# A change to a kernel

A Trainium2 kernel in Tile for eight cores. Each change is traced through the code before it is run; then its result is given, and at the end why.

## The inputs

From the reference program:

~~~python
D_MODEL = 1024
BATCH = 1
SEQ = 1024
DEPTH = 2
N_MIXERS = 2
HEAD_DIM = 64
N_HEADS = D_MODEL // HEAD_DIM
Q_BLOCK = 128
CONV_WIDTH = 31
CONV_INNER = D_MODEL
FFN_DIM = 2816
FFN_CONV_WIDTH = 3
EPS = 1e-6
N_A = (DEPTH + 1) // 2
N_B = DEPTH // 2
kernel_name = "fox_conformer_convffn_hybrid"
_drawn_inputs = setup_float32
def setup_float32(seed: int = 0) -> dict:
    key = jax.random.key(0)
    ks = iter(jax.random.split(key, 32))
    D, H, C, F = D_MODEL, N_HEADS, CONV_INNER, FFN_DIM
    out_scale = (2 * DEPTH) ** -0.5
    def nrm(shape, scale):
        return jax.random.normal(next(ks), shape, jnp.float32) * scale
    def gain(shape):
        return 1.0 + nrm(shape, 0.02)
    x = jax.random.normal(next(ks), (BATCH, SEQ, D), jnp.float32)
    fg_base = jnp.linspace(0.0, 4.0, H, dtype=jnp.float32)
    return {
        "x": x,
        "fox_norm_g": gain((N_A, D)),
        "fox_w_in": nrm((N_A, D, 3 * D + H), D ** -0.5),
        "fox_b_f": fg_base[None, :] + nrm((N_A, H), 0.1),
        "fox_q_g": gain((N_A, H, HEAD_DIM)),
        "fox_k_g": gain((N_A, H, HEAD_DIM)),
        "fox_w_o": nrm((N_A, D, D), D ** -0.5 * out_scale),
        "conv_norm_g": gain((N_B, D)),
        "conv_w_pw1": nrm((N_B, D, 2 * C), D ** -0.5),
        "conv_b_pw1": nrm((N_B, 2 * C), 0.02),
        "conv_w_dw": nrm((N_B, CONV_WIDTH, C), CONV_WIDTH ** -0.5),
        "conv_b_dw": nrm((N_B, C), 0.02),
        "conv_ln_g": gain((N_B, C)),
        "conv_w_pw2": nrm((N_B, C, D), C ** -0.5 * out_scale),
        "conv_b_pw2": nrm((N_B, D), 0.02),
        "ffn_norm_g": gain((DEPTH, D)),
        "ffn_w_up": nrm((DEPTH, D, 2 * F), D ** -0.5),
        "ffn_w_dw": nrm((DEPTH, FFN_CONV_WIDTH, 2 * F), FFN_CONV_WIDTH ** -0.5),
        "ffn_b_dw": nrm((DEPTH, 2 * F), 0.02),
        "ffn_w_down": nrm((DEPTH, F, D), F ** -0.5 * out_scale),
    }
def setup_float32(seed=0):
    import zlib
    import numpy as np
    out = dict(_drawn_inputs(seed))
    spreads = {}
    factors = {'fox_norm_g': 7.938,
     'fox_q_g': 8.0,
     'fox_k_g': 8.0,
     'conv_norm_g': 42.18,
     'conv_b_pw1': 40.837,
     'conv_b_dw': 38.148,
     'conv_ln_g': 62.578,
     'conv_b_pw2': 22.042,
     'ffn_norm_g': 4.776,
     'ffn_b_dw': 5.086}
    for name, (base, spread) in spreads.items():
        noise = np.random.default_rng([zlib.crc32(name.encode()), seed]).standard_normal(out[name].shape)
        drawn = base * np.exp(spread * noise) if base else spread * noise
        out[name] = __import__('jax').numpy.asarray(drawn.astype(out[name].dtype))
    for name, factor in factors.items():
        out[name] = (out[name] * factor).astype(out[name].dtype)
    return out
def setup_inputs():
    return {k: jnp.asarray(v).astype(jnp.bfloat16) for k, v in setup_float32(0).items()}
~~~

## The kernel

This version passes the check below. Parts that the changes do not touch are left out, as marked.

~~~python
from concourse import mybir
import concourse.bass as bass
from concourse.masks import make_identity, make_upper_triangular, make_causal_mask
D = mybir.dt
BF = D.bfloat16
F = D.float32
FR = D.float32r
A = mybir.ActivationFunctionType
O = mybir.AluOpType
X = mybir.AxisListType.X
EPS = 1e-6
ALL = [list(range(8))]
AX = ("core_a", "core_b", "hbm")
CW = (128, 128, 96)
def input_shard_spec():
    return {
# ... lines 17 to 20 left out
        "conv_b_dw": (None, AX),
    }
def kernel(tc, ins, outs):
    nc = tc.nc
    pe, dve, act, pool, sp = nc.tensor, nc.vector, nc.scalar, nc.gpsimd, nc.sync
    x = ins["x"][0]
# ... lines 27 to 33 stand in the diff
        idb = per.tile([128, 128], BF, name="idb")
        make_identity(nc, idb[:])
        idf = per.tile([128, 128], F, name="idf")
        make_identity(nc, idf[:])
        idr = per.tile([128, 128], FR, name="idr")
        dve.tensor_copy(idr[:], idf[:])
        onesf = per.tile([128, 128], F, name="onesf")
        dve.memset(onesf[:], 1.0)
        onesr = per.tile([128, 128], FR, name="onesr")
        dve.tensor_copy(onesr[:], onesf[:])
        onesb = per.tile([128, 1], BF, name="onesb")
        dve.memset(onesb[:], 1.0)
        mhalf = per.tile([128, 8], F, name="mhalf")
        dve.memset(mhalf[:], -0.5)
        mask = per.tile([128, 128], BF, name="mask")
        make_causal_mask(nc, mask[:], -1e30)
        trif = per.tile([128, 128], F, name="trif")
        make_upper_triangular(nc, trif[:], 1.0)
        trir = per.tile([128, 128], FR, name="trir")
# ... lines 53 to 97 stand in the diff
                             in_=ins["ffn_w_dw"][l].rearrange("k (g n) -> k g n", g=2)[:, :, bass.ds(pid * 352, 352)])
# ... lines 99 to 123 stand in the diff
            dve.tensor_copy(gT[:], tp[:, 0, 0:8])
            W = p1.tile([128, 8, 386], FR, name="W")
            for k in range(8):
                if k % 2:
                    act.activation(W[:, k, :], win[:, k, :], A.Copy, scale=gT[:, k:k + 1])
# ... lines 129 to 133 left out
            pg = ps.tile([128, 512], F, name="pg", tag="sm", bufs=4)
            pe.matmul(pg[:, 0:130], lhsT=onesf[0:1, :], rhs=rowf[:, 0:130], start=True, stop=True)
            gg = p1.tile([128, 130], F, name="gg")
            dve.tensor_copy(gg[:], pg[:, 0:130])
            QT = p1.tile([66, 2, 1024], FR, name="QT")
# ... lines 139 to 150 stand in the diff
                t = ps.tile([128, 8, 128], BF, name="tp", tag="sm", bufs=4)
                for k in range(8):
                    pe.transpose(t[:, k, :], xb[j][:, k * 128:(k + 1) * 128], idb[:])
                xt = p1.tile([128, 8, 128], FR, name="xT", bufs=2)
                dve.tensor_copy(xt[:], t[:])
                xT[j] = xt
                jk = p1.tile([128, 1024], BF, name="jk", bufs=2)
                s = p1.tile([128, 1], F, name="ssx", bufs=3)
                act.activation(jk[:], xb[j][:], A.Square, accum_out=s[:])
                ssx[j] = s
            def sBC(j):
# ... lines 162 to 185 stand in the diff
                    pe.transpose(t[0:66, h * 128:h * 128 + 128], qs[j % 2][:, h, :], idf[:])
                act.copy(QT[:, :, j * 128:(j + 1) * 128], t[0:66, 0:256].rearrange("p (h t) -> p h t", h=2))
            def chain(g):
                f_ = fl[:, g * 4:g * 4 + 4, :]
                nm = p1.tile([128, 4, 2], F, name="nm", bufs=2)
                na = p1.tile([128, 4, 2], F, name="na", bufs=2)
                L = p1.tile([128, 4, 2], F, name="L", bufs=2)
                dve.tensor_scalar(nm[:], f_, 0.0, None, O.min)
                dve.scalar_tensor_tensor(na[:], nm[:], 2.0, f_, O.mult, O.subtract)
# ... lines 195 to 226 stand in the diff
                for c0 in range(0, n, 512):
                    c1 = min(n, c0 + 512)
                    last = c1 == n
                    pe.matmul(S[:, c0:c1], lhsT=QT[:, h, i * 128:(i + 1) * 128], rhs=KT[:, h, c0:c1],
                              start=True, stop=not last, skip_group_check=True)
                pe.matmul(S[:, n - 128:n], lhsT=idb[:], rhs=mask[:], start=False, stop=True, skip_group_check=True)
# ... lines 233 to 239 stand in the diff
                P, m = st.pop((i, h))
                t = ps.tile([128, 8, 128], BF, name="pt", tag="sm", bufs=4)
                for k in range(i + 1):
                    pe.transpose(t[:, k, :], P[:, k * 128:(k + 1) * 128], idb[:])
                PT = p1.tile([128, 8, 128], BF, name="PT", bufs=3)
                dve.tensor_copy(PT[:, 0:i + 1, :], t[:, 0:i + 1, :])
                st[i, h] = (PT, m)
            def aV(i, h):
                PT, m = st.pop((i, h))
                t = ps.tile([128, 512], F, name="pv", tag="sm", bufs=4)
                for k in range(i + 1):
                    pe.matmul(t[:, 0:64], lhsT=PT[:, k, :], rhs=vS[:, k, h * 64:h * 64 + 64],
                              start=(k == 0), stop=(k == i))
                rs = p1.tile([128, 1], F, name="rs", bufs=3)
                dve.reciprocal(rs[:], m[:, 1:2])
                if h == 0:
                    ob[i] = p1.tile([128, 128], BF, name="ob", bufs=2)
                act.activation(ob[i][:, h * 64:h * 64 + 64], t[:, 0:64], A.Copy, scale=rs[:])
                if h == 1:
# ... lines 259 to 264 stand in the diff
                    sA(j + 1)
                sBC(j)
                if j >= 1:
                    sD(j - 1)
                if j == 4:
                    chain(0)
# ... lines 271 to 316 stand in the diff
                with tc.collective(replica_groups=ALL, shared_outs=[dst], sems=1) as cc:
                    inc = cc.remote_dma_broadcast_einops(dst, src, remote_sem=cc.sems[0],
# ... lines 319 to 329 stand in the diff
                pr = bank("pr")
                pe.matmul(pr[:, 0:128], lhsT=onesr[:], rhs=dg[:], start=True, stop=True)
                return pr
            def resid_ag(produce, res, gcol):
                hx = [p2.tile([128, 8, 2, 128], BF, name=f"hx{c}", bufs=1) for c in range(4)]
                Rg = p2.tile([128, 8, 128], F, name="Rg", bufs=1)
                xn = p2.tile([128, 8, 128], F, name="xn", bufs=2)
                sqs = []
                with tc.collective(replica_groups=ALL, shared_outs=[h[:] for h in hx] + [Rg[:]], sems=5) as cc:
                    for c in range(4):
# ... lines 340 to 344 left out
                        for m in range(2):
                            act.activation(xg[:, m, :], xn[:, 2 * c + m, :], A.Copy,
                                           scale=V1T[:, gcol + 2 * c + m:gcol + 2 * c + m + 1])
                        inc = cc.remote_dma_broadcast_einops(hx[c][:].rearrange("p r m t -> p r (m t)"),
                                                             xg[:].rearrange("p m t -> p (m t)"),
                                                             remote_sem=cc.sems[c], repeat="R p f -> S p R f")
                        sq = p2.tile([128, 2, 128], BF, name="sqx", bufs=4)
                        act.activation(sq[:], n_, A.Square)
                        sqs += [sq[:, 0, :], sq[:, 1, :]]
                    pr = rstd_bcast(sqs)
                    rs = p2.tile([128, 128], F, name="rsn", bufs=2)
                    dve.tensor_copy(rs[:], pr[:, 0:128])
                    cc.remote_dma_broadcast_einops(Rg[:], rs[:], remote_sem=cc.sems[4], repeat="R p f -> S p R f")
                    for c in range(4):
                        cc.wait_inc(cc.sems[c], inc, acquire=[hx[c][:]])
                    cc.wait_inc(cc.sems[4], inc, acquire=[Rg[:]])
                return xn, hx, Rg
            def proj_T(w, a):
                def produce(c):
                    b = bank("po")
                    for m in range(2):
                        mm = 2 * c + m
                        for r in range(8):
                            pe.matmul(b[:, m * 128:(m + 1) * 128], lhsT=w[:, r, mm * 128:(mm + 1) * 128],
                                      rhs=a[:, r, :], start=(r == 0 and m == 0), stop=(r == 7),
# ... lines 370 to 385 stand in the diff
                        ac = p2.tile([128, 8, 128], BF, name="ac", bufs=2)
                        if c == 2:
                            dve.memset(ac[96:128], 0.0)
                        us = [p2.tile([128, 1026], F, name=f"u{g}", bufs=2) for g in range(2)]
                        for g in range(2):
                            dve.memset(us[g][0:w_, 0:2], 0.0)
                        for t in range(2):
                            cv = []
                            for g in range(2):
                                u = us[g]
                                o = 2 + t * 512
                                fw = F2T[0:w_, 2 * l + g, c, :]
                                dve.tensor_tensor(u[0:w_, o:o + 512].rearrange("p (r t) -> p r t", r=4),
                                                  bk[t][g][0:w_, :].rearrange("p (r t) -> p r t", r=4),
# ... lines 400 to 412 stand in the diff
                            cc.wait_inc(cc.sems[0], inc, acquire=[aA[0][:]])
                            cc.wait_inc(cc.sems[1], inc, acquire=[aA[1][:]])
                    cc.wait_inc(cc.sems[2], inc, acquire=[aA[2][:]])
                return aA
            def down_T(wd, aA):
                bs = [bank("pd") for _ in range(4)]
# ... lines 419 to 424 left out
                def produce(c4):
                    for mi in range(2):
                        m = 2 * c4 + mi
                        for r in range(8):
                            pe.matmul(bs[c4][:, mi * 128:(mi + 1) * 128],
                                      lhsT=wd[2][0:96, r, m * 128:(m + 1) * 128], rhs=aA[2][0:96, r, :],
                                      start=False, stop=(r == 7), skip_group_check=True)
                    return bs[c4]
                return produce
# ... lines 434 to 492 stand in the diff
            bs = [bank("pf") for _ in range(2)]
            for m in range(8):
                pe.matmul(bs[m // 4][:, (m % 4) * 128:(m % 4 + 1) * 128], lhsT=x3r[:, m, :], rhs=idr[:],
                          start=(m % 4 == 0), stop=False, skip_group_check=True)
            for c in range(2):
                for r in range(8):
# ... lines 499 to 517 stand in the diff
~~~

## The check

Each version is built for the chip and then run in the instruction-level simulator with its race detector on. The run must end, and the outputs must be finite and agree with the reference within bounds. A version can fail by a data race, a semaphore race, a deadlock, NaN or inf, wrong values, a read of memory that it has not written, or a refusal by the build. The simulator fills memory that was never written with NaN and refuses most reads of bytes that still belong to an earlier tile. Tile gives a tile its slot at its first write; tiles of one tag take their slots in the order in which the code first writes them, while other ready work may be reordered; a deadlock over slots is found when the kernel is built. The race detector takes semaphore waits and drains, with what follows from them, as order. Queue order serves between TensorE's matmuls and transposes, except in the row-tile case below; on another engine it does not order a compute instruction's write after an earlier compute instruction's read, whatever the distance. It also counts as data races, when nothing orders them, two engines on one PSUM bank and 32-partition quadrant, reads included; two matmuls from different row tiles of one tiling mode into one bank and quadrant; and two Pool instructions in which different Q7 cores both read or both write the same 16 partitions, the cores being counted from each operand's start partition. A wait on an engine's compute instruction covers its earlier compute instructions. Most reads of SBUF or PSUM bytes last written under another tensor's name are refused, padding included.

## Change 1, to the kernel above

~~~diff
--- before.py
+++ after.py
@@ -27,7 +27,7 @@
     out = outs[0]
     pid = nc.partition_id()
     def act_table(i):
-        act.add_instruction(mybir.InstLoadActFuncSet(
+        return act.add_instruction(mybir.InstLoadActFuncSet(
             name=nc.get_next_instruction_name(), act_func_set_id=i, ins=[], outs=[]))
     act_table(6)
     with tc.sbuf_pool(name="per", bufs=1) as per, tc.sbuf_pool(name="wts", bufs=1) as wts:
@@ -53,45 +53,80 @@
         dve.tensor_copy(trir[:], trif[:])
         xres = per.tile([128, 8, 128], F, name="xres")
         V1T = per.tile([128, 40], F, name="V1T")
-        V2T = per.tile([128, 34], F, name="V2T")
+        V2T = per.tile([128, 3], F, name="V2T")
+        wq = per.tile([128, 32], F, name="wq")
+        epsc = per.tile([128, 1], F, name="epsc")
+        dve.memset(epsc[:], EPS)
         F2T = per.tile([128, 4, 3, 4], F, name="F2T")
         hb2 = per.tile([128, 1], F, name="hb2")
         oT = per.tile([128, 8, 128], BF, name="oT")
         with tc.sbuf_pool(name="p1", bufs=1, reuse_waits="tile") as p1, \
                 tc.psum_pool(name="ps1", bufs=1, reuse_waits="tile") as ps:
-            xb = []
+            xb = [p1.tile([128, 1024], BF, name=f"xb{j}") for j in range(8)]
             gr = p1.tile([8, 128], BF, name="gr")
-            sp.dma_start(out=gr[:], in_=ins["fox_norm_g"][0].rearrange("(k p) -> k p", p=128))
             win = p1.tile([128, 8, 386], BF, name="win")
+            row = p1.tile([1, 264], BF, name="row")
             wv = ins["fox_w_in"][0].rearrange("(k p) n -> p k n", p=128)
-            for j in range(8):
-                t = p1.tile([128, 1024], BF, name=f"xb{j}")
-                xb.append(t)
-            sp.dma_start(out=xb[0][:], in_=x[0:128, :])
-            for s, (o, n) in enumerate(((0, 128), (1024, 128), (2048, 128))):
-                act.dma_start(out=win[:, :, s * 128:s * 128 + n], in_=wv[:, :, bass.ds(pid * n + o, n)])
-            act.dma_start(out=win[:, :, 384:386], in_=wv[:, :, bass.ds(pid * 2 + 3072, 2)])
-            row = p1.tile([1, 264], BF, name="row")
-            sp.dma_start(out=row[:, 0:128], in_=ins["fox_q_g"][:, :, :].rearrange("a h d -> a (h d)"))
-            sp.dma_start(out=row[:, 128:256], in_=ins["fox_k_g"][:, :, :].rearrange("a h d -> a (h d)"))
-            sp.dma_start(out=row[:, 256:258], in_=ins["fox_b_f"][:, :])
-            for j in range(1, 8):
-                sp.dma_start(out=xb[j][:], in_=x[j * 128:(j + 1) * 128, :])
+            with tc.manual_schedule(engines={mybir.EngineType.SP}):
+                sp.dma_start(out=gr[:], in_=ins["fox_norm_g"][0].rearrange("(k p) -> k p", p=128))
+                sp.dma_start(out=xb[0][:], in_=x[0:128, :])
+                for kh in range(2):
+                    ksl = slice(4 * kh, 4 * kh + 4)
+                    for s in range(3):
+                        e = act if s == 1 else sp
+                        e.dma_start(out=win[:, ksl, s * 128:s * 128 + 128],
+                                    in_=wv[:, ksl, bass.ds(pid * 128 + s * 1024, 128)])
+                act.dma_start(out=win[:, :, 384:386], in_=wv[:, :, bass.ds(pid * 2 + 3072, 2)])
+                sp.dma_start(out=xb[1][:], in_=x[128:256, :])
+                sp.dma_start(out=row[:, 0:128], in_=ins["fox_q_g"][:, :, :].rearrange("a h d -> a (h d)"))
+                sp.dma_start(out=row[:, 128:256], in_=ins["fox_k_g"][:, :, :].rearrange("a h d -> a (h d)"))
+                sp.dma_start(out=row[:, 256:258], in_=ins["fox_b_f"][:, :])
+                for j in range(2, 8):
+                    sp.dma_start(out=xb[j][:], in_=x[j * 128:(j + 1) * 128, :])
             xown = p1.tile([128, 1024], BF, name="xown")
-            sp.dma_start(out=xown[:], in_=x[bass.ds(pid * 128, 128), :])
             wo = wts.tile([128, 8, 1024], BF, name="wo")
             wov = ins["fox_w_o"][0].rearrange("(r p) d -> p r d", p=128)
             for r in range(0, 8, 2):
                 sp.dma_start(out=wo[:, r:r + 2, :], in_=wov[:, r:r + 2, :])
+            def load_up(l, gate=None):
+                t = wts.tile([128, 2, 8, 352], BF, name=f"up{l}", tag="up")
+                if gate is not None:
+                    dve.tensor_copy(t[0:1, :, 0:8:4, 0], gate[0:1, 0:2, 0:2])
+                wu = ins["ffn_w_up"][l].rearrange("(k p) n -> p k n", p=128)
+                for g in range(2):
+                    for k in range(0, 8, 4):
+                        sp.dma_start(out=t[:, g, k:k + 4, :],
+                                     in_=wu[:, k:k + 4, bass.ds(pid * 352 + g * 2816, 352)])
+                return t
+            def load_wd(l, gate=None):
+                ts = []
+                wv_ = ins["ffn_w_down"][l].rearrange("(r c) d -> c r d", r=8)
+                for c in range(3):
+                    t = wts.tile([128, 8, 1024], BF, name=f"wd{l}{c}", tag=f"wd{c}")
+                    if gate is not None:
+                        dve.tensor_copy(t[0:1, 0:8:2, 0], gate[0:1, 0:4, 0])
+                    for r in range(0, 8, 2):
+                        sp.dma_start(out=t[0:CW[c], r:r + 2, :], in_=wv_[c * 128:c * 128 + CW[c], r:r + 2, :])
+                    ts.append(t)
+                return ts
+            up0 = load_up(0)
+            sp.dma_start(out=xown[:], in_=x[bass.ds(pid * 128, 128), :])
             V1 = p1.tile([40, 128], BF, name="V1")
             for s, (nm, l) in enumerate((("ffn_norm_g", 0), ("conv_norm_g", 0), ("ffn_norm_g", 1),
                                          ("conv_ln_g", 0), ("conv_b_pw2", 0))):
                 sp.dma_start(out=V1[s * 8:s * 8 + 8, :], in_=ins[nm][l].rearrange("(k p) -> k p", p=128))
-            V2 = p1.tile([34, 128], BF, name="V2")
-            sp.dma_start(out=V2[0:31, :], in_=ins["conv_w_dw"][0])
-            sp.dma_start(out=V2[31:32, :], in_=ins["conv_b_dw"][:, :])
+            Wr = p1.tile([32, 128], BF, name="Wr")
+            dve.memset(Wr[:], 0.0)
+            dw = ins["conv_w_dw"][0]
+            for q in range(4):
+                sp.dma_start(out=Wr[q * 8 + 1:q * 8 + 8, :].rearrange("a (s c) -> a s c", s=4),
+                             in_=dw[3:31, 32 * q:32 * q + 32].rearrange("(a s) c -> a s c", s=4))
+                sp.dma_start(out=Wr[q * 8:q * 8 + 1, 32:128].rearrange("a (s c) -> a s c", s=3),
+                             in_=dw[0:3, 32 * q:32 * q + 32].rearrange("(a s) c -> a s c", a=1))
+            V2 = p1.tile([3, 128], BF, name="V2")
+            sp.dma_start(out=V2[0:1, :], in_=ins["conv_b_dw"][:, :])
             for g in range(2):
-                sp.dma_start(out=V2[32 + g:33 + g, :], in_=ins["conv_b_pw1"][0:1, bass.ds(pid * 128 + g * 1024, 128)])
+                sp.dma_start(out=V2[1 + g:2 + g, :], in_=ins["conv_b_pw1"][0:1, bass.ds(pid * 128 + g * 1024, 128)])
             F2 = p1.tile([4, 4, 352], BF, name="F2")
             for l in range(2):
                 sp.dma_start(out=F2[0:3, 2 * l:2 * l + 2, :],
@@ -99,25 +134,11 @@
                 for g in range(2):
                     sp.dma_start(out=F2[3:4, 2 * l + g, :],
                                  in_=ins["ffn_b_dw"][l:l + 1, bass.ds(pid * 352 + g * 2816, 352)])
-            def load_up(l):
-                t = wts.tile([128, 2, 8, 352], BF, name=f"up{l}", tag="up")
-                wu = ins["ffn_w_up"][l].rearrange("(k p) n -> p k n", p=128)
-                for g in range(2):
-                    for k in range(0, 8, 4):
-                        sp.dma_start(out=t[:, g, k:k + 4, :],
-                                     in_=wu[:, k:k + 4, bass.ds(pid * 352 + g * 2816, 352)])
-                return t
-            def load_wd(l):
-                ts = []
-                wv_ = ins["ffn_w_down"][l].rearrange("(r c) d -> c r d", r=8)
-                for c in range(3):
-                    t = wts.tile([128, 8, 1024], BF, name=f"wd{l}{c}", tag=f"wd{c}")
-                    for r in range(0, 8, 2):
-                        sp.dma_start(out=t[0:CW[c], r:r + 2, :], in_=wv_[c * 128:c * 128 + CW[c], r:r + 2, :])
-                    ts.append(t)
-                return ts
-            up0 = load_up(0)
             wd0 = load_wd(0)
+            pw1 = wts.tile([128, 2, 8, 128], BF, name="pw1")
+            pwv = ins["conv_w_pw1"][0].rearrange("(k p) n -> p k n", p=128)
+            for g in range(2):
+                sp.dma_start(out=pw1[:, g, :, :], in_=pwv[:, :, bass.ds(pid * 128 + g * 1024, 128)])
             tp = ps.tile([128, 8, 128], BF, name="tp", tag="sm", bufs=4)
             pe.transpose(tp[:, 0, 0:8], gr[:], idb[0:8, 0:8])
             gT = p1.tile([128, 8], F, name="gT")
@@ -139,12 +160,11 @@
             KT = p1.tile([66, 2, 1024], FR, name="KT")
             vS = p1.tile([128, 8, 128], BF, name="vS")
             fl = p1.tile([128, 8, 2], F, name="fl")
-            run = p1.tile([128, 2], F, name="run")
-            dve.memset(run[:], 0.0)
+            hl = p1.tile([128, 8, 2, 2], FR, name="hl")
             qs = [p1.tile([128, 2, 66], F, name=f"qs{j}") for j in range(2)]
             for t in qs:
                 dve.memset(t[:, :, 64:66], 1.0)
-            ks = [p1.tile([128, 2, 66], F, name=f"ks{j}") for j in range(8)]
+            ks = p1.tile([128, 8, 2, 66], F, name="ks")
             xT = {}
             ssx = {}
             def sA(j):
@@ -162,24 +182,27 @@
                 pp = ps.tile([128, 512], F, name="pp", tag="sm", bufs=4)
                 for k in range(8):
                     pe.matmul(pp[:, 0:386], lhsT=xT[j][:, k, :], rhs=W[:, k, :], start=(k == 0), stop=(k == 7))
+                pq = p1.tile([128, 386], F, name="pq", bufs=3)
+                act.copy(pq[:], pp[:, 0:386])
                 sq = p1.tile([128, 4, 64], F, name="sq", bufs=2)
-                act.activation(sq[:].rearrange("p a b -> p (a b)"), pp[:, 0:256], A.Square)
-                pre = p1.tile([128, 6], F, name="pre", bufs=2)
+                sqf = sq[:].rearrange("p a b -> p (a b)")
+                pool.tensor_tensor(sqf, pq[:, 0:256], pq[:, 0:256], O.mult)
+                b1 = p1.tile([128, 1], F, name="b1", bufs=2)
+                pool.tensor_scalar(b1[:], ssx[j][:], EPS / 1024, EPS * EPS, O.mult, O.add)
                 ss4 = p1.tile([128, 4], F, name="ss4", bufs=2)
                 dve.reduce_sum(ss4[:], sq[:], axis=X)
-                pool.tensor_scalar(pre[:, 4:5], ssx[j][:], 1.0 / 1024, EPS, O.mult, O.add)
-                pool.tensor_scalar(pre[:, 5:6], pre[:, 4:5], EPS, None, O.mult)
-                pool.tensor_scalar(pre[:, 0:4], ss4[:], 1.0 / 64, pre[:, 5:6], O.mult, O.add)
                 rr = p1.tile([128, 5], F, name="rr", bufs=2)
-                pool.tensor_tensor(rr[:], pre[:, 0:5], mhalf[:, 0:5], O.pow)
-                q_, k_ = qs[j % 2], ks[j]
+                act.activation(rr[:, 4:5], ssx[j][:], A.Ln, scale=1.0 / 1024, bias=epsc[:])
+                act.activation(rr[:, 0:4], ss4[:], A.Ln, scale=1.0 / 64, bias=b1[:])
+                act.activation(rr[:], rr[:], A.Exp, scale=-0.5)
+                q_ = qs[j % 2]
                 for h in range(2):
-                    dve.scalar_tensor_tensor(q_[:, h, 0:64], pp[:, h * 64:h * 64 + 64], rr[:, h:h + 1],
+                    dve.scalar_tensor_tensor(q_[:, h, 0:64], pq[:, h * 64:h * 64 + 64], rr[:, h:h + 1],
                                              gg[:, h * 64:h * 64 + 64], O.mult, O.mult)
+                dve.scalar_tensor_tensor(fl[:, j, :], pq[:, 384:386], rr[:, 4:5], gg[:, 128:130], O.mult, O.add)
                 for h in range(2):
-                    act.activation(k_[:, h, 0:64], pp[:, 128 + h * 64:192 + h * 64], A.Copy, scale=rr[:, 2 + h:3 + h])
-                act.activation(vS[:, j, :], pp[:, 256:384], A.Copy, scale=rr[:, 4:5])
-                dve.scalar_tensor_tensor(fl[:, j, :], pp[:, 384:386], rr[:, 4:5], gg[:, 128:130], O.mult, O.add)
+                    pool.tensor_scalar(ks[:, j, h, 0:64], pq[:, 128 + h * 64:192 + h * 64], rr[:, 2 + h:3 + h], None, O.mult)
+                pool.tensor_scalar(vS[:, j, :], pq[:, 256:384], rr[:, 4:5], None, O.mult)
             def sD(j):
                 t = ps.tile([128, 512], F, name="tq", tag="sm", bufs=4)
                 for h in range(2):
@@ -195,32 +218,31 @@
                 act.activation(na[:], na[:], A.Exp)
                 act.activation(na[:], na[:], A.Ln, bias=1.0)
                 dve.tensor_tensor(L[:], na[:], nm[:], O.subtract)
-                runs = p1.tile([128, 4, 2], F, name="runs", bufs=2)
-                for j in range(4):
-                    dve.tensor_copy(runs[:, j, :], run[:])
-                    dve.tensor_tensor(run[:], run[:], L[:, j, :], O.add)
-                hl = p1.tile([128, 4, 8], FR, name="hl", bufs=2)
-                for s, src in ((0, L), (2, runs)):
-                    v = src[:].rearrange("p a b -> p (a b)")
-                    dve.tensor_copy(hl[:, s, :], v)
-                    dve.tensor_tensor(hl[:, s + 1, :], v, hl[:, s, :].bitcast(F), O.subtract)
+                g4 = slice(4 * g, 4 * g + 4)
+                dve.tensor_copy(hl[:, g4, 0, :], L[:])
+                dve.tensor_tensor(hl[:, g4, 1, :], L[:], hl[:, g4, 0, :].bitcast(F), O.subtract)
                 pc = ps.tile([128, 512], F, name="pc", tag="sm", bufs=4)
-                pe.matmul(pc[:, 0:16], lhsT=trir[:], rhs=hl[:, 0:2, :].rearrange("p a b -> p (a b)"), start=True, stop=False)
-                pe.matmul(pc[:, 0:16], lhsT=onesr[:], rhs=hl[:, 2:4, :].rearrange("p a b -> p (a b)"), start=False, stop=True)
-                cu = p1.tile([128, 8], F, name="cu", bufs=2)
-                dve.reduce_sum(cu[:], pc[:, 0:16].rearrange("p (s c) -> p c s", s=2), axis=X)
-                cb = p1.tile([128, 8], BF, name="cb", bufs=2)
+                pe.matmul(pc[:, 0:16], lhsT=trir[:], rhs=hl[:, g4].rearrange("p a b c -> p (a b c)"),
+                          start=True, stop=False, skip_group_check=True)
+                prev = list(range(4 * g + 3))
+                for jp in prev:
+                    a0 = max(0, jp + 1 - 4 * g)
+                    pe.matmul(pc[:, 4 * a0:16].rearrange("p (a b) -> p a b", b=4), lhsT=onesr[:],
+                              rhs=hl[:, jp].rearrange("p b c -> p (b c)").unsqueeze(1).to_broadcast([128, 4 - a0, 4]),
+                              start=False, stop=(jp == prev[-1]), skip_group_check=True)
+                cu = p1.tile([128, 4, 2], F, name="cu", bufs=2)
+                dve.reduce_sum(cu[:], pc[:, 0:16].rearrange("p (j s h) -> p j h s", s=2, h=2), axis=X)
+                cb = p1.tile([128, 4, 2], BF, name="cb", bufs=2)
                 dve.tensor_copy(cb[:], cu[:])
-                for j in range(4):
-                    k_ = ks[g * 4 + j]
-                    dve.tensor_copy(k_[:, :, 64], cb[:, 2 * j:2 * j + 2])
-                    dve.tensor_tensor(k_[:, :, 65], cu[:, 2 * j:2 * j + 2], cb[:, 2 * j:2 * j + 2], O.subtract)
+                dve.tensor_copy(ks[:, g4, :, 64], cb[:])
+                dve.tensor_tensor(ks[:, g4, :, 65], cu[:], cb[:], O.subtract)
             def sK(j):
                 t = ps.tile([128, 512], F, name="tk", tag="sm", bufs=4)
                 for h in range(2):
-                    pe.transpose(t[0:66, h * 128:h * 128 + 128], ks[j][:, h, :], idf[:])
+                    pe.transpose(t[0:66, h * 128:h * 128 + 128], ks[:, j, h, :], idf[:])
                 act.copy(KT[:, :, j * 128:(j + 1) * 128], t[0:66, 0:256].rearrange("p (h t) -> p h t", h=2))
             st = {}
+            le = [None]
             def aS(i, h):
                 n = (i + 1) * 128
                 S = ps.tile([128, 1024], F, name="S", tag="big", bufs=2)
@@ -233,7 +255,7 @@
                 m = p1.tile([128, 2], F, name="m", bufs=4)
                 dve.reduce_max(m[:, 0:1], S[:, 0:n], axis=X, negate=True)
                 P = p1.tile([128, 1024], BF, name="P", bufs=3)
-                act.activation(P[:, 0:n], S[:, 0:n], A.Exp, bias=m[:, 0:1], scale=1.0, accum_out=m[:, 1:2])
+                le[0] = act.activation(P[:, 0:n], S[:, 0:n], A.Exp, bias=m[:, 0:1], scale=1.0, accum_out=m[:, 1:2])
                 st[i, h] = (P, m)
             ob = {}
             def aP(i, h):
@@ -259,6 +281,18 @@
                     t2 = ps.tile([128, 8, 128], BF, name="ot", tag="sm", bufs=4)
                     pe.transpose(t2[:, 0, :], ob[i][:], idb[:])
                     dve.tensor_copy(oT[:, i, :], t2[:, 0, :])
+            units = [(i, h) for i in range(8) for h in range(2)]
+            U = len(units)
+            pos = [0]
+            def step():
+                n = pos[0]
+                pos[0] += 1
+                if n < U:
+                    aS(*units[n])
+                if 1 <= n <= U:
+                    aP(*units[n - 1])
+                if n >= 2:
+                    aV(*units[n - 2])
             sA(0)
             for j in range(8):
                 if j < 7:
@@ -271,46 +305,41 @@
                 if j == 5:
                     for jj in range(4):
                         sK(jj)
+                if j >= 5:
+                    for _ in range(3 if j == 7 else 2):
+                        step()
             sD(7)
             chain(1)
-            units = [(i, h) for i in range(8) for h in range(2)]
-            U = len(units)
-            for n in range(U + 2):
-                if n == 8:
-                    for jj in range(4, 8):
-                        sK(jj)
-                if n < U:
-                    aS(*units[n])
-                if 1 <= n <= U:
-                    aP(*units[n - 1])
-                if n >= 2:
-                    aV(*units[n - 2])
+            for jj in range(4, 8):
+                sK(jj)
+            while pos[0] < U + 2:
+                step()
             t = ps.tile([128, 8, 128], BF, name="tv", tag="sm", bufs=4)
             pe.transpose(t[:, 0, 0:40], V1[:], idb[0:40, 0:40])
-            pe.transpose(t[:, 1, 0:34], V2[:], idb[0:34, 0:34])
+            pe.transpose(t[:, 1, 0:3], V2[:], idb[0:3, 0:3])
+            pe.transpose(t[:, 1, 4:36], Wr[:], idb[0:32, 0:32])
             for lg in range(4):
                 for c in range(3):
                     o_ = (lg * 3 + c) * 4
                     pe.transpose(t[0:CW[c], 2, o_:o_ + 4], F2[:, lg, c * 128:c * 128 + CW[c]], idb[0:4, 0:4])
             dve.tensor_copy(V1T[:], t[:, 0, 0:40])
-            dve.tensor_copy(V2T[:], t[:, 1, 0:34])
+            dve.tensor_copy(V2T[:], t[:, 1, 0:3])
+            dve.tensor_copy(wq[:], t[:, 1, 4:36])
             for c in range(3):
                 dve.tensor_copy(F2T[0:CW[c], :, c, :],
                                 t[0:CW[c], 2, 0:48].rearrange("p (a c b) -> p a c b", a=4, c=3)[:, :, c, :])
-            act.activation(hb2[:], V2T[:, 33:34], A.Copy, scale=0.5)
+            act.activation(hb2[:], V2T[:, 2:3], A.Copy, scale=0.5)
             t = ps.tile([128, 8, 128], BF, name="tx", tag="sm", bufs=4)
             for k in range(8):
                 pe.transpose(t[:, k, :], xown[:, k * 128:(k + 1) * 128], idb[:])
             dve.tensor_copy(xres[:], t[:])
-        act_table(18)
+        tl = act_table(18)
+        tc.add_manual_dep(tl.ins, le[0].ins.name,
+                          mybir.DependencyInfo(mybir.DependencyClass.NoSync, mybir.DependencyReason.DATA), reason="table")
         with tc.sbuf_pool(name="p2", bufs=1, reuse_waits="tile") as p2, \
                 tc.psum_pool(name="ps2", bufs=1, reuse_waits="tile") as ps:
             def bank(nm):
                 return ps.tile([128, 512], F, name=nm, tag="b", bufs=8)
-            pw1 = p2.tile([128, 2, 8, 128], BF, name="pw1")
-            pwv = ins["conv_w_pw1"][0].rearrange("(k p) n -> p k n", p=128)
-            for g in range(2):
-                sp.dma_start(out=pw1[:, g, :, :], in_=pwv[:, :, bass.ds(pid * 128 + g * 1024, 128)])
             pw2 = wts.tile([128, 8, 1024], BF, name="pw2", tag="wo")
             pw2v = ins["conv_w_pw2"][0].rearrange("(r p) d -> p r d", p=128)
             def a2a(src, dst):
@@ -319,11 +348,13 @@
                                                          rearrange="R p S f -> S p R f")
                     cc.wait_inc(cc.sems[0], inc, acquire=[dst])
             def rstd_bcast(sqs):
-                pss = bank("pss")
-                for n, s in enumerate(sqs):
-                    pe.matmul(pss[:, 0:1], lhsT=s, rhs=onesb[:], start=(n == 0), stop=(n == 7))
+                if isinstance(sqs, list):
+                    pss = bank("pss")
+                    for n, s in enumerate(sqs):
+                        pe.matmul(pss[:, 0:1], lhsT=s, rhs=onesb[:], start=(n == 0), stop=(n == 7))
+                    sqs = pss[:, 0:1]
                 v = p2.tile([128, 2], F, name="rv", bufs=2)
-                dve.tensor_scalar(v[:, 0:1], pss[:, 0:1], 1.0 / 1024, EPS, O.mult, O.add)
+                dve.tensor_scalar(v[:, 0:1], sqs, 1.0 / 1024, EPS, O.mult, O.add)
                 pool.tensor_tensor(v[:, 1:2], v[:, 0:1], mhalf[:, 0:1], O.pow)
                 dg = p2.tile([128, 128], FR, name="rdg", bufs=2)
                 dve.tensor_scalar(dg[:], idf[:], v[:, 1:2], None, O.mult)
@@ -370,16 +401,33 @@
                                       skip_group_check=True)
                     return b
                 return produce
+            def proj_H(w, a):
+                bs = [bank("po") for _ in range(4)]
+                def mm(m, r, start):
+                    pe.matmul(bs[m // 2][:, (m % 2) * 128:(m % 2 + 1) * 128], lhsT=w[:, r, m * 128:(m + 1) * 128],
+                              rhs=a[:, r, :], start=start, stop=(r == 7), skip_group_check=True)
+                for r in range(4):
+                    for m in range(8):
+                        mm(m, r, r == 0 and m % 2 == 0)
+                def produce(c):
+                    for m in (2 * c, 2 * c + 1):
+                        for r in range(4, 8):
+                            mm(m, r, False)
+                    return bs[c]
+                return produce
             def ffn_up(l, up, hx, Rg):
                 aA = [p2.tile([128, 8, 128], BF, name=f"aA{c}", bufs=1) for c in range(3)]
                 with tc.collective(replica_groups=ALL, shared_outs=[a[:] for a in aA], sems=3) as cc:
                     for c in range(3):
                         w_ = CW[c]
                         bk = [[bank("pu") for _ in range(2)] for _ in range(2)]
-                        for kc in range(4):
-                            for t in range(2):
-                                for g in range(2):
-                                    for m in range(2):
+                        order = [(kc, t, g, m) for kc in range(4) for t in range(2) for g in range(2) for m in range(2)]
+                        if c:
+                            order.sort(key=lambda v: (v[1], v[2], v[0], v[3]))
+                        if True:
+                            if True:
+                                if True:
+                                    for kc, t, g, m in order:
                                         k = 2 * kc + m
                                         pe.matmul(bk[t][g][0:w_, :], lhsT=up[:, g, k, c * 128:c * 128 + w_],
                                                   rhs=hx[kc][:, 4 * t:4 * t + 4, m, :], start=(k == 0), stop=(k == 7))
@@ -400,13 +448,19 @@
                                                   Rg[0:w_, 4 * t:4 * t + 4, :], O.mult)
                                 s = p2.tile([128, 512], F, name=f"cv{g}", bufs=2)
                                 act.activation(s[0:w_], u[0:w_, o:o + 512], A.Identity, bias=fw[:, 3:4], scale=fw[:, 2:3])
-                                dve.scalar_tensor_tensor(s[0:w_], u[0:w_, o - 1:o + 511], fw[:, 1:2], s[0:w_], O.mult, O.add)
+                                if g == 1 and c < 2:
+                                    s1 = p2.tile([128, 512], F, name="s1", bufs=2)
+                                    act.activation(s1[0:w_], u[0:w_, o - 1:o + 511], A.Copy, scale=fw[:, 1:2])
+                                    pool.tensor_tensor(s[0:w_], s[0:w_], s1[0:w_], O.add)
+                                else:
+                                    dve.scalar_tensor_tensor(s[0:w_], u[0:w_, o - 1:o + 511], fw[:, 1:2], s[0:w_], O.mult, O.add)
                                 dve.scalar_tensor_tensor(s[0:w_], u[0:w_, o - 2:o + 510], fw[:, 0:1], s[0:w_], O.mult, O.add)
                                 cv.append(s)
                             sg = p2.tile([128, 512], F, name="sg", bufs=2)
                             act.activation(sg[0:w_], cv[0][0:w_], A.Silu)
-                            dve.tensor_tensor(ac[0:w_, 4 * t:4 * t + 4, :].rearrange("p r t -> p (r t)"),
-                                              sg[0:w_], cv[1][0:w_], O.mult)
+                            (dve if c == 2 else pool).tensor_tensor(
+                                ac[0:w_, 4 * t:4 * t + 4, :].rearrange("p r t -> p (r t)"),
+                                sg[0:w_], cv[1][0:w_], O.mult)
                         inc = cc.remote_dma_broadcast_einops(aA[c][:], ac[:], remote_sem=cc.sems[c],
                                                              rearrange="R p S f -> S p R f")
                         if c == 1:
@@ -434,59 +488,80 @@
             oA = p2.tile([128, 8, 128], BF, name="oA")
             a2a(oT[:], oA[:])
             x1, hx, Rg = resid_ag(proj_T(wo, oA), xres, 0)
+            dve.tensor_copy(pw2[0:1, 0:8:2, 0], Rg[0:1, 0:4, 0])
             for r in range(0, 8, 2):
                 sp.dma_start(out=pw2[:, r:r + 2, :], in_=pw2v[:, r:r + 2, :])
             aA = ffn_up(0, up0, hx, Rg)
-            up1 = load_up(1)
             x2, hx, Rg = resid_ag(down_T(wd0, aA), x1, 8)
-            wd1 = load_wd(1)
-            dgs = p2.tile([128, 31, 128], BF, name="dgs")
-            for k in range(31):
-                pool.tensor_scalar(dgs[:, k, :], idb[:], V2T[:, k:k + 1], None, O.mult)
-            cu = p2.tile([128, 1054], BF, name="cu")
-            dve.memset(cu[:, 0:30], 0.0)
-            bk = [[bank("pw") for _ in range(2)] for _ in range(2)]
-            for kc in range(4):
-                for t in range(2):
-                    for g in range(2):
+            up1 = load_up(1, Rg)
+            ist = p2.tile([128, 32], F, name="ist")
+            dve.tensor_tensor(ist[:], idf[:, 0:32], idf[:, 32:64], O.add)
+            dve.tensor_tensor(ist[:], ist[:], idf[:, 64:96], O.add)
+            dve.tensor_tensor(ist[:], ist[:], idf[:, 96:128], O.add)
+            wst = p2.tile([128, 32, 32], BF, name="wst")
+            dve.tensor_tensor(wst[:], ist[:].unsqueeze(1).to_broadcast([128, 32, 32]),
+                              wq[:].unsqueeze(2).to_broadcast([128, 32, 32]), O.mult)
+            cU = p2.tile([128, 4, 1056], BF, name="cU")
+            dve.memset(cU[:, :, 0:32], 0.0)
+            xb2 = p2.tile([128, 8, 128], F, name="xb2")
+            for m in range(8):
+                pool.tensor_scalar(xb2[:, m, :], x2[:, m, :], V1T[:, 32 + m:33 + m], None, O.add)
+            cO = p2.tile([128, 8, 128], BF, name="cO")
+            v4 = "p (r t) -> p r t"
+            for t in range(2):
+                bk = [bank("pw") for _ in range(2)]
+                for kc in range(4):
+                    for g in (1, 0):
                         for m in range(2):
                             k = 2 * kc + m
-                            pe.matmul(bk[t][g][:], lhsT=pw1[:, g, k, :], rhs=hx[kc][:, 4 * t:4 * t + 4, m, :],
+                            pe.matmul(bk[g][:], lhsT=pw1[:, g, k, :], rhs=hx[kc][:, 4 * t:4 * t + 4, m, :],
                                       start=(k == 0), stop=(k == 7))
-            cO = p2.tile([128, 8, 128], BF, name="cO")
-            for t in range(2):
                 rv = Rg[:, 4 * t:4 * t + 4, :]
                 a_ = p2.tile([128, 512], F, name="cv0", bufs=2)
                 g_ = p2.tile([128, 512], F, name="cv1", bufs=2)
-                v4 = "p (r t) -> p r t"
-                dve.tensor_tensor(g_[:].rearrange(v4, r=4), bk[t][1][:].rearrange(v4, r=4), rv, O.mult)
+                cu = p2.tile([128, 512], BF, name="cu", bufs=2)
+                dve.tensor_tensor(g_[:].rearrange(v4, r=4), bk[1][:].rearrange(v4, r=4), rv, O.mult)
                 act.activation(g_[:], g_[:], A.Tanh, bias=hb2[:], scale=0.5)
                 act.activation(g_[:], g_[:], A.Copy, bias=0.5, scale=0.5)
-                dve.tensor_tensor(a_[:].rearrange(v4, r=4), bk[t][0][:].rearrange(v4, r=4), rv, O.mult)
-                dve.scalar_tensor_tensor(cu[:, 30 + t * 512:542 + t * 512], a_[:], V2T[:, 32:33], g_[:], O.add, O.mult)
+                dve.tensor_tensor(a_[:].rearrange(v4, r=4), bk[0][:].rearrange(v4, r=4), rv, O.mult)
+                dve.scalar_tensor_tensor(cu[:], a_[:], V2T[:, 1:2], g_[:], O.add, O.mult)
+                n = 0
+                for q in range(4):
+                    for s in range(4):
+                        o = 31 - s + t * 512
+                        e = (dve.tensor_copy, act.copy, dve.tensor_copy, dve.tensor_copy,
+                             pool.tensor_copy)[n % 5]
+                        n += 1
+                        e(cU[32 * s:32 * s + 32, q, o:o + 512], cu[32 * q:32 * q + 32, :])
             for t in range(2):
                 b = bank("pc")
-                for k in range(31):
-                    pe.matmul(b[:], lhsT=dgs[:, k, :], rhs=cu[:, t * 512 + k:t * 512 + k + 512],
-                              start=(k == 0), stop=(k == 30))
+                for a in range(8):
+                    for q in range(4):
+                        pe.matmul(b[32 * q:32 * q + 32, :], lhsT=wst[:, q * 8 + a, :],
+                                  rhs=cU[:, q, t * 512 + 4 * a:t * 512 + 4 * a + 512],
+                                  start=(a == 0), stop=(a == 7), skip_group_check=True, tile_position=(0, 32 * q))
                 act.activation(cO[:, 4 * t:4 * t + 4, :].rearrange("p r t -> p (r t)"), b[:], A.Identity,
-                               bias=V2T[:, 31:32])
+                               bias=V2T[:, 0:1])
             cA = p2.tile([128, 8, 128], BF, name="oA")
             a2a(cO[:], cA[:])
-            xb2 = p2.tile([128, 8, 128], F, name="xb2")
-            for m in range(8):
-                pool.tensor_scalar(xb2[:, m, :], x2[:, m, :], V1T[:, 32 + m:33 + m], None, O.add)
-            sq = p2.tile([128, 8, 128], BF, name="sqc")
-            act.activation(sq[:], cA[:], A.Square)
-            pr = rstd_bcast([sq[:, r, :] for r in range(8)])
+            pG = bank("pG")
+            for r in range(8):
+                pe.matmul(pG[:, 0:128], lhsT=cA[:, r, :], rhs=cA[:, r, :], start=(r == 0), stop=(r == 7))
+            gd = p2.tile([128, 128], F, name="gd")
+            gs = p2.tile([128, 1], F, name="gs")
+            dve.scalar_tensor_tensor(gd[:], pG[:, 0:128], 1.0, idf[:], O.mult, O.mult, accum_out=gs[:])
+            pr = rstd_bcast(gs[:])
             rs = p2.tile([128, 128], F, name="rsn", bufs=2)
             dve.tensor_copy(rs[:], pr[:, 0:128])
             z = p2.tile([128, 8, 128], BF, name="z")
-            for r in range(8):
-                zf = p2.tile([128, 128], F, name="zf", bufs=3)
-                dve.tensor_tensor(zf[:], cA[:, r, :], rs[:], O.mult)
-                act.activation(z[:, r, :], zf[:], A.Silu, scale=V1T[:, 24 + r:25 + r])
-            x3, hx, Rg = resid_ag(proj_T(pw2, z), xb2, 16)
+            for r2 in range(4):
+                zf = p2.tile([128, 2, 128], F, name="zf", bufs=3)
+                for r in range(2):
+                    rr_ = 2 * r2 + r
+                    dve.scalar_tensor_tensor(zf[:, r, :], cA[:, rr_, :], V1T[:, 24 + rr_:25 + rr_], rs[:], O.mult, O.mult)
+                act.activation(z[:, 2 * r2:2 * r2 + 2, :], zf[:], A.Silu)
+            x3, hx, Rg = resid_ag(proj_H(pw2, z), xb2, 16)
+            wd1 = load_wd(1, Rg)
             aA = ffn_up(1, up1, hx, Rg)
             x3r = p2.tile([128, 8, 128], FR, name="x3r")
             act.copy(x3r[:], x3[:])
@@ -499,19 +574,20 @@
                     for s in range(2):
                         pe.matmul(bs[s][:], lhsT=aA[c][:, r, :], rhs=wd1[c][:, r, s * 512:(s + 1) * 512],
                                   start=False, stop=False, skip_group_check=True)
-            fin = [p2.tile([128, 8, 512], BF, name=f"fin{s}") for s in range(2)]
-            with tc.collective(replica_groups=ALL, shared_outs=[f[:] for f in fin], sems=2) as cc:
-                for s in range(2):
+            fin = [p2.tile([128, 8, 2, 128], BF, name=f"hx{c}", bufs=1) for c in range(4)]
+            fin = [f[:].rearrange("p r m t -> p r (m t)") for f in fin]
+            with tc.collective(replica_groups=ALL, shared_outs=fin, sems=4) as cc:
+                for s in range(4):
+                    b = bs[s // 2][:, (s % 2) * 256:(s % 2) * 256 + 256]
                     for r in range(8):
-                        pe.matmul(bs[s][:], lhsT=aA[2][0:96, r, :], rhs=wd1[2][0:96, r, s * 512:(s + 1) * 512],
+                        pe.matmul(b, lhsT=aA[2][0:96, r, :], rhs=wd1[2][0:96, r, s * 256:(s + 1) * 256],
                                   start=False, stop=(r == 7), skip_group_check=True)
-                    fo = p2.tile([128, 512], BF, name="fo", bufs=2)
-                    act.copy(fo[:], bs[s][:])
-                    inc = cc.remote_dma_broadcast_einops(fin[s][:], fo[:], remote_sem=cc.sems[s],
+                    fo = p2.tile([128, 256], BF, name="fo", bufs=4)
+                    (act.copy if s % 2 else dve.tensor_copy)(fo[:], b)
+                    inc = cc.remote_dma_broadcast_einops(fin[s], fo[:], remote_sem=cc.sems[s],
                                                          repeat="R p f -> S p R f")
-                for s in range(2):
-                    cc.wait_inc(cc.sems[s], inc, acquire=[fin[s][:]])
+                for s in range(4):
+                    cc.wait_inc(cc.sems[s], inc, acquire=[fin[s]])
             ov = out[0].rearrange("(r p) d -> p r d", p=128)
-            for s in range(2):
-                for r in range(0, 8, 2):
-                    (sp if r % 4 else act).dma_start(out=ov[:, r:r + 2, s * 512:(s + 1) * 512], in_=fin[s][:, r:r + 2, :])
+            for s in range(4):
+                (sp if s % 2 else act).dma_start(out=ov[:, :, s * 256:(s + 1) * 256], in_=fin[s])
~~~

### Trace

1. The hunks in order.
- `act_table` returns its instruction.
- `V2T` shrinks to 3 columns; `wq`, `epsc`, `Wr` are new; loads move into `manual_schedule`; `load_up`/`load_wd` gain `gate`; `pw1` moves to `wts`.
- `hl` and `ks` become single tiles.
- `sBC` evacuates `pp` into `pq`, and uses Ln/Exp and Pool.
- `chain` sums blocks with broadcast matmuls into `pc`.
- `step()` starts attention at j=5; the table load is tied to `le[0]`.
- `rstd_bcast` takes a list or an AP; `proj_H` is new; `ffn_up` reorders matmuls and uses Pool.
- The convolution becomes 32-column tiles over `cU` and `wst`, filled by DVE, ACT and Pool copies.
- The norm uses a Gram diagonal; `fin` reuses the `hx` slots in four pieces.

2. Loads. `win` is written for k 0..3 and 4..7, three column groups each, plus 384:386: complete. `Wr` is zeroed by `dve.memset(Wr[:], 0.0)` before its DMAs. Row q*8 takes taps 0..2 in columns 32:128; rows q*8+1.. take 28 taps as 7 by 4. The V2 transpose has 3 columns, an odd count; the Trainium skill (PSUM) says the half-word after the last element is zeroed. That is column 3, unused, and `Wr` lands at 4:36. `V2T[:, 0:1]`, `1:2`, `2:3` are depthwise bias, value bias and gate bias, as read later.

3. `sBC`. Does the new formula keep the epsilon? `b1` = ssx*EPS/1024 + EPS*EPS, which equals EPS*(ssx/1024+EPS), the old `pre[:, 5:6]`. exp(-0.5 ln v) is v to the -0.5. Pool reads only SBUF (`pq`, `ssx`, `rr`), so no PSUM operand reaches it.

4. `chain`. g=0: jp=0,1,2 give a0=1,2,3, so block 0's total reaches blocks 1..3, and block 2's reaches block 3. g=1: jp=0..3 have a0=0, jp=4,5,6 have a0=1,2,3. `start=True` covers all 16 columns first; the rest accumulate. The read `p (j s h) -> p j h s` matches `hl`'s [j, s, h]. Values hold.

5. Early attention. j=5 issues n=0,1 (i=0); j=6 n=2,3 (i=1); j=7 n=4,5,6 (i=2,2,3). Unit 6 needs QT block 3 and KT 0..3, written by `sD(3)` and `sK(0..3)` before. The remaining steps follow `sK(4..7)`. The `m` tiles of n-2, n-1, n are alive: 3 of 4 slots. No slot cycle shows.

6. Gates. `t[0:1, :, 0:8:4, 0]` is [1,2,2] against `gate[0:1, 0:2, 0:2]`; `t[0:1, 0:8:2, 0]` is [1,4]. The later DMAs overwrite these elements, and the shared tile orders them.

7. Up-projection. After sorting, banks are first written in (t, g) order, four of eight. Pool's `s[0:w_]` and `ac` operands have c<2, so 128 partitions from partition 0, with Q7 core k on 16k. `cv`, `s1` and `sg` are tracked tiles.

8. Convolution arithmetic. `o = 31 - s + t * 512`: partition 32s+c, column x holds time x-31+s. Tap index is 4a+s-1, so output time T reads T+4a-31+s = T+k-30, causal as before. t=1, s=3 writes 540..1051; the last read (a=7) ends at 512+28+511 = 1051. Columns 0:32 are zeroed first. No unwritten column is read.

9. Tiled matmuls. `b[32*q:32*q+32, :]` with `tile_position=(0, 32*q)` keeps K=128, so one row tile and four column tiles. The skill's zero region is bank by written quadrant, so four `start` flags do not disturb one another.

10. The Pool copies. With `n % 5`, Pool takes n=4, 9, 14. n=4 is q=1, s=0: it writes 0..31 and reads `cu[32:64]`. n=9 is q=2, s=1: it writes 32..63 and reads 64..95. n=14 is q=3, s=2: it writes 64..95 and reads 96..127. Counting from each operand's start, core 0 reads 32..47 at n=4 and writes 32..47 at n=9. Among the three copies, and again for t=1, only cores 0 and 1 serve any group, so they do not clash with each other.

11. Do they clash with another Pool instruction? `pool.tensor_scalar(xb2[:, m, :], x2[:, m, :], ...)` runs eight times over 128 partitions: core 2 reads and writes 32..47, core 3 48..63. Against n=4, cores 2 and 0 both read 32..47; against n=9, cores 2 and 0 both write 32..47. The check counts this pair as a race unless ordered. The Trainium skill (GPSIMD Engine Reference) says consecutive Pool instructions are no barrier between Q7 cores.

12. Is there a wait between them? A copy waits for DVE's `cu`, which comes from `a_`, `g_`, the pw matmuls, `Rg` and `V2T`. None of these reads `xb2`, and no printed instruction between the `xb2` loop and the copies consumes a Pool result. `xb2` is first read in `resid_ag(proj_H(pw2, z), xb2, 16)`, later. `xb2`, `x2`, `cu` and `cU` are different tiles, so tile tracking gives no edge. Moving `xb2` later in the queue would not supply one either. The next `O.pow` on Pool is ordered through cU, cO and the collective. The pair stays open.

13. Remaining places. The diagonal of `pG` is the per-token sum of squares, which `gs` receives. `proj_H` starts each bank at m even, r=0, and m odd overwrites cleared bits; four banks plus `pss` and `pr` fit in eight. `fin` matches the `hx` shapes, and the halves of `bs[s // 2]` share a bank in one tile, which Tile serialises between PE, DVE and ACT.

14. Weighing. Values, extents, slots and operands hold. The one open matter is the shifted Pool copies beside the full-width `xb2` operations, with no semaphore path between them. Whether the builder adds a wait there is not shown. The forecast is a data race on Pool's cores.

Verdict before the run: it fails with a data race (chance of passing: 37 in 100).

### Result

The version passed the check.

## Why change 1 passed

A near version was refused by the build:

~~~text
ValueError: Not enough space for pool "p2" with 123.59375 kb per partition, max_allocated=0 in MemoryType.SB. There was 118.71875 kb per partition left
Pool allocated at kernel.py:376
~~~

From that version to this one:

~~~diff
--- before.py
+++ after.py
@@ -575,18 +575,19 @@
                         pe.matmul(bs[s][:], lhsT=aA[c][:, r, :], rhs=wd1[c][:, r, s * 512:(s + 1) * 512],
                                   start=False, stop=False, skip_group_check=True)
-            fin = [p2.tile([128, 8, 512], BF, name=f"fin{s}") for s in range(2)]
-            with tc.collective(replica_groups=ALL, shared_outs=[f[:] for f in fin], sems=2) as cc:
-                for s in range(2):
+            fin = [p2.tile([128, 8, 2, 128], BF, name=f"hx{c}", bufs=1) for c in range(4)]
+            fin = [f[:].rearrange("p r m t -> p r (m t)") for f in fin]
+            with tc.collective(replica_groups=ALL, shared_outs=fin, sems=4) as cc:
+                for s in range(4):
+                    b = bs[s // 2][:, (s % 2) * 256:(s % 2) * 256 + 256]
                     for r in range(8):
-                        pe.matmul(bs[s][:], lhsT=aA[2][0:96, r, :], rhs=wd1[2][0:96, r, s * 512:(s + 1) * 512],
+                        pe.matmul(b, lhsT=aA[2][0:96, r, :], rhs=wd1[2][0:96, r, s * 256:(s + 1) * 256],
                                   start=False, stop=(r == 7), skip_group_check=True)
-                    fo = p2.tile([128, 512], BF, name="fo", bufs=2)
-                    act.copy(fo[:], bs[s][:])
-                    inc = cc.remote_dma_broadcast_einops(fin[s][:], fo[:], remote_sem=cc.sems[s],
+                    fo = p2.tile([128, 256], BF, name="fo", bufs=4)
+                    (act.copy if s % 2 else dve.tensor_copy)(fo[:], b)
+                    inc = cc.remote_dma_broadcast_einops(fin[s], fo[:], remote_sem=cc.sems[s],
                                                          repeat="R p f -> S p R f")
-                for s in range(2):
-                    cc.wait_inc(cc.sems[s], inc, acquire=[fin[s][:]])
+                for s in range(4):
+                    cc.wait_inc(cc.sems[s], inc, acquire=[fin[s]])
             ov = out[0].rearrange("(r p) d -> p r d", p=128)
-            for s in range(2):
-                for r in range(0, 8, 2):
-                    (sp if r % 4 else act).dma_start(out=ov[:, r:r + 2, s * 512:(s + 1) * 512], in_=fin[s][:, r:r + 2, :])
+            for s in range(4):
+                (sp if s % 2 else act).dma_start(out=ov[:, :, s * 256:(s + 1) * 256], in_=fin[s])
~~~

The easiest break was SBUF space. The build refused the near version because "p2" wanted 123.59375 KiB with 118.71875 KiB left, 4.875 KiB short.

The two versions differ only around `fin`. There `fin0` and `fin1` are new names in `p2`, each [128, 8, 512] BF, 8 KiB per partition, 16 KiB together. Here `fin = [p2.tile([128, 8, 2, 128], BF, name=f"hx{c}", bufs=1) for c in range(4)]` takes the four 4 KiB slots that `resid_ag` already owns, since equal names share slots. `fo` stays at 2 KiB (2 of 1 KiB, now 4 of 512 B). The need falls to 107.59375 KiB, leaving 11.125 KiB.

Sharing opens one question: a peer could push `fin` while this core still reads `hx`. Each sender's `fo` follows matmuls on `aA[2]`, which holds a piece from every core, sent after that core's last `ffn_up` matmuls on `hx`. That data path orders it.

The pass shows that the detector reported no race between the shifted Pool copies and `xb2`. The likely order: `xb2` needs only `x2` and `V1T`, so it can go on Pool before the second `resid_ag`'s `O.pow`. DVE's wait for that pow covers it, and `dg`, `pr`, `rs`, `Rg` and `cu` follow. The schedule is not printed.

On a chip. No chip run of this version is shown, and a pass in the simulator leaves that open.

The trace in hindsight. Step 12 went wrong. It says "no printed instruction between the `xb2` loop and the copies consumes a Pool result" and considers moving `xb2` only later. It took code order for Pool's order, though ready work may be reordered. `x2` is written before the `xg` copies that read it, while `pool.tensor_tensor(v[:, 1:2], ...)` still waits for squares, eight matmuls and a DVE step. So `xb2` may go first, and `dve.tensor_scalar(dg[:], idf[:], v[:, 1:2], ...)` then waits on Pool. Step 12 did not test this path, yet step 14 forecast a race from it.

No step formed the space question, though `p2` gained `cU` (8.25 KiB), `wst`, `s1` and others (`xb2` was there before, and moving `pw1` to `wts` takes the same 4 KiB from the need of `p2` and from the space left). Step 13 says only that "`fin` matches the `hx` shapes". It checks neither the 16 KiB saved nor the peers' writes into slots just read.

The mapping in steps 10 and 11 recounts correctly; what failed was the claim that no order exists.

To carry over. When a late buffer takes over an earlier tile's name, count the bytes saved and find what ends every core's old reads before a peer writes. Before calling two Pool instructions unordered, test whether the earlier-ready one can precede a Pool result that another engine waits for.
